# A change to a kernel

A Trainium2 kernel in Tile for eight cores. Each change is traced through the code before it is run; then its result is given, and at the end why.

## The inputs

From the reference program:

~~~python
D_MODEL = 1024
BATCH = 1
SEQ = 2048
DEPTH = 1
CHUNK = 64
D_MIX = D_MODEL
LRU_WIDTH = D_MIX // 2
LRU_HEADS = 8
LRU_HEAD_DIM = LRU_WIDTH // LRU_HEADS
CONV_WIDTH = 4
LRU_C = 8.0
POOL_WIDTH = D_MIX - LRU_WIDTH
POOL_WINDOWS = (2, 4, 8, 16)
POOL_GROUPS = len(POOL_WINDOWS)
POOL_GROUP_DIM = POOL_WIDTH // POOL_GROUPS
D_IN = 2 * LRU_WIDTH + POOL_WIDTH
D_FF = ((8 * D_MODEL // 3 + 255) // 256) * 256
EPS = 1e-6
kernel_name = "hybrid_rglru_multiscale_pool_swiglu"
_first_inputs = setup_float32
_narrow_inputs = setup_float32
~~~

The reference program's inputs, by name, type and shape, before any split over the cores:

~~~text
x: bfloat16 [1, 2048, 1024]
norm_mix_g: bfloat16 [1, 1024]
w_in: bfloat16 [1, 1024, 1536]
conv_w: bfloat16 [1, 4, 512]
conv_b: bfloat16 [1, 512]
gate_a_w: bfloat16 [1, 8, 64, 64]
gate_a_b: bfloat16 [1, 512]
gate_x_w: bfloat16 [1, 8, 64, 64]
gate_x_b: bfloat16 [1, 512]
lru_lambda: bfloat16 [1, 512]
pool_w: bfloat16 [1, 4, 128, 128]
pool_b: bfloat16 [1, 512]
pool_scale: bfloat16 [1, 512]
norm_lru_g: bfloat16 [1, 512]
norm_pool_g: bfloat16 [1, 512]
w_out: bfloat16 [1, 1024, 1024]
norm_ffn_g: bfloat16 [1, 1024]
ffn_w1: bfloat16 [1, 1024, 2816]
ffn_w3: bfloat16 [1, 1024, 2816]
ffn_w2: bfloat16 [1, 2816, 1024]
final_norm_g: bfloat16 [1024]
~~~

## The kernel

This version passes the check below.

~~~python
import numpy as np
import concourse.bass as bass
import concourse.tile as tile
from concourse import mybir
F32 = mybir.dt.float32
BF16 = mybir.dt.bfloat16
ACT = mybir.ActivationFunctionType
ALU = mybir.AluOpType
GROUPS = [list(range(8))]
P = 128
T = 256
HALO = 16
TH = T + HALO
D = 1024
KD = 8
FF = 2816
KF = 22
WINDOWS = (2, 4, 8, 16)
NCST = 1 + 64 + 96
def input_shard_spec():
    return {}
def _table():
    tab = np.zeros((8, P, NCST), np.float32)
    for pid in range(8):
        tab[pid, :, 0] = 1.0 if pid > 0 else 0.0
        pos = pid * T + np.arange(HALO)
        for g, w in enumerate(WINDOWS):
            tab[pid, :, 1 + g * 16:1 + (g + 1) * 16] = w / np.minimum(pos + 1, w)
        for t in range(4):
            for r in range(8):
                m = 1.0 if r < pid else 0.0
                c = t * 8 + r
                tab[pid, :, 65 + c] = 0.0 if r == 0 else m
                tab[pid, :, 97 + c] = 0.0 if r == 0 else 1.0 - m
                tab[pid, :, 129 + c] = m
    return tab
def kernel(tc, ins, outs):
    nc = tc.nc
    out = outs[0]
    x = ins["x"]
    pid = nc.sync.partition_id()
    ident_d = nc.inline_tensor(np.eye(P, dtype=np.float32), name="ident_tab")
    tab_d = nc.inline_tensor(_table(), name="core_tab")
    from contextlib import ExitStack
    with ExitStack() as st:
        wpool = st.enter_context(tc.sbuf_pool(name="wpool", bufs=1))
        cpool = st.enter_context(tc.sbuf_pool(name="cpool", bufs=1))
        early = ExitStack()
        lp = early.enter_context(tc.sbuf_pool(name="lp", bufs=1))
        ps = st.enter_context(tc.psum_pool(name="ps", bufs=4))
        acc_p = st.enter_context(tc.psum_pool(name="accp", bufs=1))
        def mm(shape, dt=F32, name="mm"):
            return ps.tile(shape, dt, name=name, tag="mm")
        xt = [cpool.tile([P, D], BF16, name=f"xt{t}") for t in range(2)]
        xh = cpool.tile([HALO, D], BF16, name="xh")
        xf = x[0]
        for t in range(2):
            nc.sync.dma_start(out=xt[t][:], in_=xf[bass.ds(pid * T + t * P, P), :])
        hoff = (pid + 7) % 8 * T + (T - HALO)
        nc.sync.dma_start(out=xh[:], in_=xf[bass.ds(hoff, HALO), :])
        prm = cpool.tile([64, P], BF16, name="prm")
        rows = {}
        r0 = 0
        for nm, n in (("conv_w", 16), ("conv_b", 4), ("gate_a_b", 4), ("gate_x_b", 4), ("lru_lambda", 4),
                      ("pool_b", 4), ("pool_scale", 4), ("norm_lru_g", 4), ("norm_pool_g", 4),
                      ("norm_mix_g", 8), ("norm_ffn_g", 8)):
            src = ins[nm][0]
            src = src.flatten() if len(src.shape) > 1 else src
            nc.gpsimd.dma_start(out=prm[r0:r0 + n, :], in_=src.rearrange("(n c) -> n c", c=P))
            rows[nm] = r0
            r0 += n
        ident_f = cpool.tile([P, P], F32, name="ident_f")
        nc.scalar.dma_start(out=ident_f[:], in_=ident_d[:, :])
        cst = cpool.tile([P, NCST], F32, name="cst")
        nc.sync.dma_start(out=cst[:], in_=tab_d[bass.ds(pid, 1), :, :].rearrange("o p c -> (o p) c"))
        w_in = [lp.tile([P, KD, 512], BF16, name=f"w_in{b}") for b in range(3)]
        for b in (0, 2, 1):
            nc.sync.dma_start(out=w_in[b][:], in_=ins["w_in"][0][:, b * 512:(b + 1) * 512].rearrange("(k p) c -> p k c", p=P))
        ga = cpool.tile([P, 4, P], BF16, name="ga")
        gx = cpool.tile([P, 4, P], BF16, name="gx")
        nc.gpsimd.memset(ga[:], 0.0)
        nc.gpsimd.memset(gx[:], 0.0)
        for gt, nm in ((ga, "gate_a_w"), (gx, "gate_x_w")):
            src = ins[nm][0].rearrange("(t e) i j -> e i t j", e=2)
            for e in range(2):
                nc.scalar.dma_start(out=gt[e * 64:(e + 1) * 64, :, e * 64:(e + 1) * 64], in_=src[e])
        pw = cpool.tile([P, 4, P], BF16, name="pw")
        nc.scalar.dma_start(out=pw[:], in_=ins["pool_w"][0].rearrange("g c d -> c g d"))
        w_out = wpool.tile([P, 8, D], BF16, name="w_out")
        nc.sync.dma_start(out=w_out[:], in_=ins["w_out"][0].rearrange("(k p) c -> p k c", p=P))
        fcol = [0, 256, 768, 1280, 1792, 2304, 2816]
        w1 = []
        w3 = []
        for i in range(6):
            a, b = fcol[i], fcol[i + 1]
            t1 = wpool.tile([P, KD, b - a], BF16, name=f"w1_{i}")
            t3 = wpool.tile([P, KD, b - a], BF16, name=f"w3_{i}")
            nc.sync.dma_start(out=t1[:], in_=ins["ffn_w1"][0][:, a:b].rearrange("(k p) c -> p k c", p=P))
            nc.sync.dma_start(out=t3[:], in_=ins["ffn_w3"][0][:, a:b].rearrange("(k p) c -> p k c", p=P))
            w1.append(t1)
            w3.append(t3)
        gfin = cpool.tile([P, D], BF16, name="gfin")
        nc.sync.dma_start(out=gfin[:], in_=ins["final_norm_g"][None, :].broadcast_to([P, D]))
        ident = cpool.tile([P, P], BF16, name="ident")
        nc.vector.tensor_copy(ident[:], ident_f[:])
        eps = cpool.tile([P, 1], F32, name="eps")
        nc.vector.memset(eps[:], 1e-6)
        ones = cpool.tile([P, 1], BF16, name="ones")
        nc.vector.memset(ones[:], 1.0)
        zeros = cpool.tile([P, T], F32, name="zeros")
        nc.vector.memset(zeros[:], 0.0)
        q25 = cpool.tile([P, 1], F32, name="q25")
        nc.vector.memset(q25[:], 0.25)
        ssx = cpool.tile([P, 3], F32, name="ssx")
        nc.vector.memset(ssx[:], 1.0)
        sq = cpool.tile([P, D], BF16, name="sqj")
        for t in range(2):
            nc.scalar.activation(sq[:], xt[t][:], ACT.Square, accum_out=ssx[:, t:t + 1])
        nc.scalar.activation(sq[:HALO, :], xh[:], ACT.Square, accum_out=ssx[:HALO, 2:3])
        rsx = cpool.tile([P, 3], F32, name="rsx")
        nc.scalar.activation(rsx[:], ssx[:], ACT.Sqrt, bias=eps[:], scale=1.0 / D)
        nc.vector.reciprocal(rsx[:], rsx[:])
        nc.vector.tensor_tensor(rsx[:, 2:3], rsx[:, 2:3], cst[:, 0:1], ALU.mult)
        prm_ps = mm([P, 64], BF16, "prm_ps")
        nc.tensor.transpose(prm_ps[:], prm[:], ident[:64, :64])
        pc = cpool.tile([P, 64], F32, name="pc")
        nc.vector.tensor_copy(pc[:], prm_ps[:])
        def col(nm, i):
            return pc[:, rows[nm] + i:rows[nm] + i + 1]
        def cols(nm, n):
            return pc[:, rows[nm]:rows[nm] + n]
        hT = lp.tile([P, KD, TH], BF16, name="hT")
        for t in (0, 1):
            xn = lp.tile([P, D], BF16, name="xn", tag="xn", bufs=2)
            nc.vector.tensor_scalar(xn[:], xt[t][:], rsx[:, t:t + 1], None, ALU.mult)
            tp = mm([P, KD, P], BF16, "tp")
            for k in range(KD):
                nc.tensor.transpose(tp[:, k, :], xn[:, k * P:(k + 1) * P], ident[:])
            nc.vector.tensor_tensor(hT[:, :, HALO + t * P:HALO + (t + 1) * P], tp[:],
                                    cols("norm_mix_g", 8).unsqueeze(2).broadcast_to([P, KD, P]), ALU.mult)
        xnh = lp.tile([HALO, D], BF16, name="xnh", tag="xn", bufs=2)
        nc.vector.tensor_scalar(xnh[:], xh[:], rsx[:HALO, 2:3], None, ALU.mult)
        tph = mm([P, KD, HALO], BF16, "tph")
        for k in range(KD):
            nc.tensor.transpose(tph[:, k, :], xnh[:, k * P:(k + 1) * P], ident[:HALO, :HALO])
        nc.vector.tensor_tensor(hT[:, :, 0:HALO], tph[:],
                                cols("norm_mix_g", 8).unsqueeze(2).broadcast_to([P, KD, HALO]), ALU.mult)
        sp = cpool.tile([P, 4], F32, name="sp")
        lamn = cpool.tile([P, 4], F32, name="lamn")
        nc.vector.tensor_scalar(lamn[:], cols("lru_lambda", 4), -1.0, None, ALU.mult)
        nab = cpool.tile([P, 4], F32, name="nab")
        nc.vector.tensor_tensor(nab[:], lamn[:], cols("lru_lambda", 4), ALU.min)
        ee = cpool.tile([P, 4], F32, name="ee")
        nc.scalar.activation(ee[:], nab[:], ACT.Exp)
        nc.scalar.activation(sp[:], ee[:], ACT.Ln, bias=1.0)
        nc.vector.scalar_tensor_tensor(sp[:], lamn[:], 0.0, sp[:], ALU.max, ALU.add)
        psp = cpool.tile([P, 4], F32, name="psp")
        nsp = cpool.tile([P, 4], F32, name="nsp")
        nc.vector.tensor_scalar(psp[:], sp[:], 4.0, None, ALU.mult)
        nc.vector.tensor_scalar(nsp[:], sp[:], -4.0, None, ALU.mult)
        hb = cpool.tile([P, 8], F32, name="hb")
        nc.vector.tensor_scalar(hb[:], pc[:, rows["gate_a_b"]:rows["gate_a_b"] + 8], 0.5, None, ALU.mult)
        pbs = cpool.tile([P, 4], F32, name="pbs")
        nc.vector.tensor_tensor(pbs[:], cols("pool_b", 4), cols("pool_scale", 4), ALU.mult)
        cdiag = lp.tile([P, 16, P], BF16, name="cdiag")
        for j in range(16):
            nc.vector.tensor_scalar(cdiag[:, j, :], ident[:], col("conv_w", j), None, ALU.mult)
        def u_tile(b, m, lo):
            u = mm([P, TH], F32, "u")
            for k in range(KD):
                nc.tensor.matmul(u[:, lo:], lhsT=w_in[b][:, k, m * P:(m + 1) * P], rhs=hT[:, k, lo:],
                                 start=(k == 0), stop=(k == KD - 1))
            return u
        ul = lp.tile([P, 4, TH], BF16, name="ul")
        xc = lp.tile([P, 4, T], BF16, name="xc")
        tr = lp.tile([P, 4, T], F32, name="tr")
        ti = lp.tile([P, 4, T], BF16, name="ti")
        aa = lp.tile([P, 4, T], F32, name="aa")
        qq = lp.tile([P, 4, T], F32, name="qq")
        ix = ti
        bb = qq
        hl = lp.tile([P, 4, T], F32, name="hl")
        gl = lp.tile([P, 4, T], BF16, name="gl")
        sr = lp.tile([P, 4], F32, name="sr")
        xch = lp.tile([P, 8], F32, name="xch")
        for m in range(4):
            u = u_tile(0, m, 0)
            nc.scalar.copy(ul[:, m, :], u[:])
            cv = mm([P, T], F32, "cv")
            for k in range(4):
                nc.tensor.matmul(cv[:], lhsT=cdiag[:, k * 4 + m, :], rhs=ul[:, m, HALO - 3 + k:HALO - 3 + k + T],
                                 start=(k == 0), stop=(k == 3))
            nc.vector.tensor_scalar(xc[:, m, :], cv[:], col("conv_b", m), None, ALU.add)
            gr = mm([P, 2, T], F32, "gr")
            nc.tensor.matmul(gr[:, 0, :], lhsT=ga[:, m, :], rhs=xc[:, m, :], start=True, stop=True)
            nc.tensor.matmul(gr[:, 1, :], lhsT=gx[:, m, :], rhs=xc[:, m, :], start=True, stop=True)
            nc.scalar.activation(tr[:, m, :], gr[:, 0, :], ACT.Tanh, bias=hb[:, m:m + 1], scale=0.5,
                                 accum_out=sr[:, m:m + 1])
            nc.scalar.activation(ti[:, m, :], gr[:, 1, :], ACT.Tanh, bias=hb[:, 4 + m:5 + m], scale=0.5)
            nc.scalar.activation(aa[:, m, :], tr[:, m, :], ACT.Exp, bias=nsp[:, m:m + 1], scale=nsp[:, m:m + 1])
            nc.scalar.activation(tr[:, m, :], tr[:, m, :], ACT.Tanh, bias=psp[:, m:m + 1], scale=psp[:, m:m + 1])
            nc.scalar.activation(qq[:, m, :], aa[:, m, :], ACT.Square)
            nc.vector.scalar_tensor_tensor(ix[:, m, :], ti[:, m, :], 1.0, xc[:, m, :], ALU.add, ALU.mult)
            nc.vector.scalar_tensor_tensor(qq[:, m, :], qq[:, m, :], 1.0, tr[:, m, :], ALU.add, ALU.mult)
        nc.vector.scalar_tensor_tensor(sr[:], sr[:], float(T), nsp[:], ALU.add, ALU.mult)
        nc.scalar.activation(xch[:, 0:4], sr[:], ACT.Exp)
        nc.scalar.activation(bb[:], qq[:], ACT.Sqrt, scale=0.25)
        for m in range(4):
            nc.vector.scalar_tensor_tensor(bb[:, m, :], bb[:, m, :], 0.5e-6, ix[:, m, :], ALU.max, ALU.mult)
            nc.vector.tensor_tensor_scan(hl[:, m, :], aa[:, m, :], bb[:, m, :], 0.0, ALU.mult, ALU.add)
        nc.vector.tensor_copy(xch[:, 4:8], hl[:, :, T - 1])
        xall = lp.tile([P, 8, 8], F32, name="xall")
        with tc.collective(replica_groups=GROUPS, shared_outs=[xall[:]], sems=1) as cc:
            (recv,) = cc.sems
            inc = cc.remote_dma_broadcast_einops(xall[:], xch[:], remote_sem=recv, repeat="R p f -> S p R f")
            cc.wait_inc(recv, inc, acquire=[xall[:]])
        up = lp.tile([P, 4, TH], BF16, name="up")
        yp = lp.tile([P, 4, T], BF16, name="yp")
        y2 = lp.tile([P, 8, T], BF16, name="y2")
        yg = lp.tile([P, 8, T], BF16, name="yg")
        for g in range(4):
            u = u_tile(2, g, 0)
            nc.scalar.copy(up[:, g, :], u[:])
            cur = up[:, g, :]
            sh = 1
            for lev in range(g + 1):
                nxt = lp.tile([P, TH], F32, name=f"s{g}_{lev}", tag="spool", bufs=2)
                lo = 2 * sh - 1
                nc.vector.tensor_tensor(nxt[:, lo:], cur[:, lo:], cur[:, lo - sh:TH - sh], ALU.add)
                cur = nxt[:]
                sh *= 2
            nc.vector.tensor_tensor(cur[:, HALO:2 * HALO], cur[:, HALO:2 * HALO], cst[:, 1 + g * 16:17 + g * 16], ALU.mult)
            pl = lp.tile([P, T], BF16, name="pl", bufs=2)
            nc.vector.scalar_tensor_tensor(pl[:], cur[:, HALO:], 1.0 / WINDOWS[g], up[:, g, HALO:], ALU.mult, ALU.subtract)
            pp = mm([P, T], F32, "pp")
            nc.tensor.matmul(pp[:], lhsT=pw[:, g, :], rhs=pl[:], start=True, stop=True)
            nc.scalar.activation(yp[:, g, :], pp[:], ACT.Identity, bias=pbs[:, g:g + 1], scale=col("pool_scale", g))
            nc.scalar.activation(y2[:, 4 + g, :], yp[:, g, :], ACT.Square)
            nc.vector.tensor_scalar(yg[:, 4 + g, :], yp[:, g, :], col("norm_pool_g", g), None, ALU.mult)
        for m in range(4):
            u = u_tile(1, m, HALO)
            nc.scalar.activation(gl[:, m, :], u[:, HALO:], ACT.Gelu_apprx_tanh)
        hr = cpool.tile([P, 2, D], F32, name="hr")
        def branch(base, src):
            stt = mm([P, 2], F32, "stt")
            for t in range(2):
                for k in range(4):
                    nc.tensor.matmul(stt[:, t:t + 1], lhsT=y2[:, base + k, t * P:(t + 1) * P], rhs=ones[:],
                                     start=(k == 0), stop=(k == 3))
            rs = cpool.tile([P, 2], F32, name=f"rs{base}")
            nc.scalar.activation(rs[:], stt[:], ACT.Sqrt, bias=eps[:], scale=1.0 / 512)
            nc.vector.reciprocal(rs[:], rs[:])
            acc = [[acc_p.tile([P, 512], F32, name=f"acc{t}{h}") for h in range(2)] for t in range(2)]
            for k in range(4):
                for t in range(2):
                    for h in range(2):
                        nc.tensor.matmul(acc[t][h][:], lhsT=yg[:, base + k, t * P:(t + 1) * P],
                                         rhs=w_out[:, base + k, h * 512:(h + 1) * 512], start=(k == 0), stop=(k == 3))
            for t in range(2):
                for h in range(2):
                    nc.vector.scalar_tensor_tensor(hr[:, t, h * 512:(h + 1) * 512], acc[t][h][:], rs[:, t:t + 1],
                                                   src(t, h), ALU.mult, ALU.add)
        branch(4, lambda t, h: xt[t][:, h * 512:(h + 1) * 512])
        ca = lp.tile([P, 4, 8], F32, name="ca")
        ch = lp.tile([P, 4, 8], F32, name="ch")
        cs = lp.tile([P, 4, 8], F32, name="cs")
        v = lambda a: a.rearrange("p (t r) -> p t r", t=4)
        nc.vector.tensor_tensor(ca[:], xall[:, :, 0:4].rearrange("p r t -> p t r"), v(cst[:, 65:97]), ALU.mult)
        nc.vector.tensor_tensor(ca[:], ca[:], v(cst[:, 97:129]), ALU.add)
        nc.vector.tensor_tensor(ch[:], xall[:, :, 4:8].rearrange("p r t -> p t r"), v(cst[:, 129:161]), ALU.mult)
        f = lambda a: a[:].rearrange("p t r -> p (t r)")
        nc.vector.tensor_tensor_scan(f(cs), f(ca), f(ch), 0.0, ALU.mult, ALU.add)
        yl = lp.tile([P, 4, T], BF16, name="yl")
        for m in range(4):
            nc.vector.tensor_tensor_scan(hl[:, m, :], aa[:, m, :], bb[:, m, :], cs[:, m, 7:8], ALU.mult, ALU.add)
            nc.vector.tensor_tensor(yl[:, m, :], hl[:, m, :], gl[:, m, :], ALU.mult)
            nc.scalar.activation(y2[:, m, :], yl[:, m, :], ACT.Square)
            nc.vector.tensor_scalar(yg[:, m, :], yl[:, m, :], col("norm_lru_g", m), None, ALU.mult)
        branch(0, lambda t, h: hr[:, t, h * 512:(h + 1) * 512])
        early.close()
        late = st.enter_context(tc.sbuf_pool(name="late", bufs=1, reuse_waits="tile"))
        w2 = []
        for i in range(2):
            t2 = late.tile([P, 11, D], BF16, name=f"w2_{i}")
            nc.sync.dma_start(out=t2[:], in_=ins["ffn_w2"][0][i * 1408:(i + 1) * 1408, :].rearrange("(k p) c -> p k c", p=P))
            w2.append(t2)
        ssf = cpool.tile([P, 2], F32, name="ssf")
        rsf = cpool.tile([P, 2], F32, name="rsf")
        h2T = late.tile([P, KD, T], BF16, name="h2T")
        for t in range(2):
            nc.scalar.activation(sq[:], hr[:, t, :], ACT.Square, accum_out=ssf[:, t:t + 1])
            nc.scalar.activation(rsf[:, t:t + 1], ssf[:, t:t + 1], ACT.Sqrt, bias=eps[:], scale=1.0 / D)
            nc.vector.reciprocal(rsf[:, t:t + 1], rsf[:, t:t + 1])
            hn = late.tile([P, D], BF16, name=f"hn{t}")
            nc.vector.tensor_scalar(hn[:], hr[:, t, :], rsf[:, t:t + 1], None, ALU.mult)
            tp = mm([P, KD, P], BF16, "tp2")
            for k in range(KD):
                nc.tensor.transpose(tp[:, k, :], hn[:, k * P:(k + 1) * P], ident[:])
            nc.vector.tensor_tensor(h2T[:, :, t * P:(t + 1) * P], tp[:],
                                    cols("norm_ffn_g", 8).unsqueeze(2).broadcast_to([P, KD, P]), ALU.mult)
        ff = late.tile([P, KF, T], BF16, name="ff")
        for m in range(KF):
            ci = max(i for i in range(6) if fcol[i] <= m * P)
            o = m * P - fcol[ci]
            g = mm([P, T], F32, "g")
            u = mm([P, T], F32, "u3")
            for k in range(KD):
                nc.tensor.matmul(g[:], lhsT=w1[ci][:, k, o:o + P], rhs=h2T[:, k, :], start=(k == 0), stop=(k == KD - 1))
            for k in range(KD):
                nc.tensor.matmul(u[:], lhsT=w3[ci][:, k, o:o + P], rhs=h2T[:, k, :], start=(k == 0), stop=(k == KD - 1))
            sg = late.tile([P, T], F32, name="sg", bufs=2)
            nc.scalar.activation(sg[:], g[:], ACT.Silu)
            nc.vector.tensor_tensor(ff[:, m, :], sg[:], u[:], ALU.mult)
        ssg = cpool.tile([P, 2, 2], F32, name="ssg")
        rsg = cpool.tile([P, 2], F32, name="rsg")
        for t in range(2):
            acc = [acc_p.tile([P, 512], F32, name=f"acc{t}{h}") for h in range(2)]
            for k in range(KF):
                for h in range(2):
                    nc.tensor.matmul(acc[h][:], lhsT=ff[:, k, t * P:(t + 1) * P],
                                     rhs=w2[k // 11][:, k % 11, h * 512:(h + 1) * 512], start=(k == 0), stop=(k == KF - 1))
            for h in range(2):
                nc.vector.tensor_tensor(hr[:, t, h * 512:(h + 1) * 512], hr[:, t, h * 512:(h + 1) * 512], acc[h][:], ALU.add)
                nc.scalar.activation(sq[:, h * 512:(h + 1) * 512], hr[:, t, h * 512:(h + 1) * 512], ACT.Square,
                                     accum_out=ssg[:, t, h:h + 1])
            nc.vector.tensor_tensor(ssg[:, t, 0:1], ssg[:, t, 0:1], ssg[:, t, 1:2], ALU.add)
            nc.scalar.activation(rsg[:, t:t + 1], ssg[:, t, 0:1], ACT.Sqrt, bias=eps[:], scale=1.0 / D)
            nc.vector.reciprocal(rsg[:, t:t + 1], rsg[:, t:t + 1])
            ob = late.tile([P, D], BF16, name=f"ob{t}")
            nc.vector.scalar_tensor_tensor(ob[:], hr[:, t, :], rsg[:, t:t + 1], gfin[:], ALU.mult, ALU.mult)
            oall = nc.dram_tensor(f"oall{t}", [8, P, D], BF16)
            with tc.collective(replica_groups=GROUPS, shared_outs=[oall[:, :, :]], sems=1) as cc:
                (recv,) = cc.sems
                inc = cc.remote_dma_broadcast_einops(oall[:, :, :], ob[:], remote_sem=recv, repeat="R p f -> S R p f")
                cc.wait_inc(recv, inc, acquire=[oall[:, :, :]])
            nc.sync.dma_start(out=out[0].rearrange("(r t p) f -> t r p f", r=8, t=2)[t], in_=oall[:, :, :])
~~~

## The check

Each version is built for the chip and then run in the instruction-level simulator with its race detector on. The run must end, and the outputs must be finite and agree with the reference within bounds. A version can fail by a data race, a semaphore race, a deadlock, NaN or inf, wrong values, a read of memory that it has not written, or a refusal by the build. The simulator fills memory that was never written with NaN and refuses most reads of bytes that still belong to an earlier tile. Tile gives a tile its slot at its first write; tiles of one tag take their slots in the order in which the code first writes them, while other ready work may be reordered; a deadlock over slots is found when the kernel is built. The race detector takes semaphore waits and drains, with what follows from them, as order. Queue order serves between TensorE's matmuls and transposes, except in the row-tile case below; on another engine it does not order a compute instruction's write after an earlier compute instruction's read, whatever the distance. It also counts as data races, when nothing orders them, two engines on one PSUM bank and 32-partition quadrant, reads included; two matmuls from different row tiles of one tiling mode into one bank and quadrant; and two Pool instructions in which different Q7 cores both read or both write the same 16 partitions, the cores being counted from each operand's start partition. A wait on an engine's compute instruction covers its earlier compute instructions. Most reads of SBUF or PSUM bytes last written under another tensor's name are refused, padding included.

## Change 1, to the kernel above

~~~diff
--- before.py
+++ after.py
@@ -2,6 +2,8 @@
 import concourse.bass as bass
 import concourse.tile as tile
 from concourse import mybir
+from concourse.libnrt import PhysicalAddress, logical_to_physical_core_id
+from concourse.kernels.custom_comms.operand import get_peer_info
 F32 = mybir.dt.float32
 BF16 = mybir.dt.bfloat16
 ACT = mybir.ActivationFunctionType
@@ -34,6 +36,23 @@
                 tab[pid, :, 97 + c] = 0.0 if r == 0 else 1.0 - m
                 tab[pid, :, 129 + c] = m
     return tab
+def _route(arm):
+    base = arm.logical - arm.logical % 8
+    ph = logical_to_physical_core_id(base, arm.node_id_4, trn_type="TRN2")
+    dst = PhysicalAddress.from_phys(ph, node_id=arm.pa.node_id)
+    peer = get_peer_info(arm.pa, dst)
+    assert dst.rid == arm.pa.rid
+    m, keep = peer.peer_dma_mask, 0
+    for e in range(16):
+        if m >> e & 1 and bin(keep).count("1") < 8:
+            keep |= 1 << e
+    assert bin(keep).count("1") == 8
+    return arm.logical % 8, peer.peer_pid, peer.peer_routing_id, keep
+def _send(tc, cc, i, dst, src):
+    for arm in tc.SwitchCoreId([mybir.EngineType.Pool], n=512):
+        rank, pnc, rid, mask = _route(arm)
+        cc.remote_dma(dst[:, rank, :], src, remote_sem=cc.sems[i], pid=pnc, routing_id=rid, dma_engine_mask=mask)
+    cc.wait_inc(cc.sems[i], 64, acquire=[dst])
 def kernel(tc, ins, outs):
     nc = tc.nc
     out = outs[0]
@@ -91,12 +110,14 @@
         fcol = [0, 256, 768, 1280, 1792, 2304, 2816]
         w1 = []
         w3 = []
+        w13 = []
         for i in range(6):
             a, b = fcol[i], fcol[i + 1]
-            t1 = wpool.tile([P, KD, b - a], BF16, name=f"w1_{i}")
-            t3 = wpool.tile([P, KD, b - a], BF16, name=f"w3_{i}")
-            nc.sync.dma_start(out=t1[:], in_=ins["ffn_w1"][0][:, a:b].rearrange("(k p) c -> p k c", p=P))
-            nc.sync.dma_start(out=t3[:], in_=ins["ffn_w3"][0][:, a:b].rearrange("(k p) c -> p k c", p=P))
+            t13 = wpool.tile([P, 2, KD, b - a], BF16, name=f"w13_{i}")
+            w13.append(t13)
+            t1, t3 = t13[:, 0], t13[:, 1]
+            nc.sync.dma_start(out=t1, in_=ins["ffn_w1"][0][:, a:b].rearrange("(k p) c -> p k c", p=P))
+            nc.sync.dma_start(out=t3, in_=ins["ffn_w3"][0][:, a:b].rearrange("(k p) c -> p k c", p=P))
             w1.append(t1)
             w3.append(t3)
         gfin = cpool.tile([P, D], BF16, name="gfin")
@@ -313,24 +334,23 @@
             nc.vector.tensor_tensor(ff[:, m, :], sg[:], u[:], ALU.mult)
         ssg = cpool.tile([P, 2, 2], F32, name="ssg")
         rsg = cpool.tile([P, 2], F32, name="rsg")
-        for t in range(2):
-            acc = [acc_p.tile([P, 512], F32, name=f"acc{t}{h}") for h in range(2)]
-            for k in range(KF):
+        oall = [w13[1 + t][:].rearrange("p a k c -> p (a k c)").rearrange("p (r f) -> p r f", r=8) for t in range(2)]
+        orow = out[0].rearrange("(r t p) f -> t p r f", r=8, t=2)
+        with tc.collective(replica_groups=GROUPS, shared_outs=oall, sems=2) as cc:
+            for t in range(2):
+                acc = [acc_p.tile([P, 512], F32, name=f"acc{t}{h}") for h in range(2)]
+                for k in range(KF):
+                    for h in range(2):
+                        nc.tensor.matmul(acc[h][:], lhsT=ff[:, k, t * P:(t + 1) * P],
+                                         rhs=w2[k // 11][:, k % 11, h * 512:(h + 1) * 512], start=(k == 0), stop=(k == KF - 1))
                 for h in range(2):
-                    nc.tensor.matmul(acc[h][:], lhsT=ff[:, k, t * P:(t + 1) * P],
-                                     rhs=w2[k // 11][:, k % 11, h * 512:(h + 1) * 512], start=(k == 0), stop=(k == KF - 1))
-            for h in range(2):
-                nc.vector.tensor_tensor(hr[:, t, h * 512:(h + 1) * 512], hr[:, t, h * 512:(h + 1) * 512], acc[h][:], ALU.add)
-                nc.scalar.activation(sq[:, h * 512:(h + 1) * 512], hr[:, t, h * 512:(h + 1) * 512], ACT.Square,
-                                     accum_out=ssg[:, t, h:h + 1])
-            nc.vector.tensor_tensor(ssg[:, t, 0:1], ssg[:, t, 0:1], ssg[:, t, 1:2], ALU.add)
-            nc.scalar.activation(rsg[:, t:t + 1], ssg[:, t, 0:1], ACT.Sqrt, bias=eps[:], scale=1.0 / D)
-            nc.vector.reciprocal(rsg[:, t:t + 1], rsg[:, t:t + 1])
-            ob = late.tile([P, D], BF16, name=f"ob{t}")
-            nc.vector.scalar_tensor_tensor(ob[:], hr[:, t, :], rsg[:, t:t + 1], gfin[:], ALU.mult, ALU.mult)
-            oall = nc.dram_tensor(f"oall{t}", [8, P, D], BF16)
-            with tc.collective(replica_groups=GROUPS, shared_outs=[oall[:, :, :]], sems=1) as cc:
-                (recv,) = cc.sems
-                inc = cc.remote_dma_broadcast_einops(oall[:, :, :], ob[:], remote_sem=recv, repeat="R p f -> S R p f")
-                cc.wait_inc(recv, inc, acquire=[oall[:, :, :]])
-            nc.sync.dma_start(out=out[0].rearrange("(r t p) f -> t r p f", r=8, t=2)[t], in_=oall[:, :, :])
+                    nc.vector.tensor_tensor(hr[:, t, h * 512:(h + 1) * 512], hr[:, t, h * 512:(h + 1) * 512], acc[h][:], ALU.add)
+                    nc.scalar.activation(sq[:, h * 512:(h + 1) * 512], hr[:, t, h * 512:(h + 1) * 512], ACT.Square,
+                                         accum_out=ssg[:, t, h:h + 1])
+                nc.vector.tensor_tensor(ssg[:, t, 0:1], ssg[:, t, 0:1], ssg[:, t, 1:2], ALU.add)
+                nc.scalar.activation(rsg[:, t:t + 1], ssg[:, t, 0:1], ACT.Sqrt, bias=eps[:], scale=1.0 / D)
+                nc.vector.reciprocal(rsg[:, t:t + 1], rsg[:, t:t + 1])
+                ob = late.tile([P, D], BF16, name=f"ob{t}")
+                nc.vector.scalar_tensor_tensor(ob[:], hr[:, t, :], rsg[:, t:t + 1], gfin[:], ALU.mult, ALU.mult)
+                _send(tc, cc, t, oall[t], ob[:])
+                nc.sync.dma_start(out=orow[t], in_=oall[t])
~~~

### Trace

1. The diff, hunk by hunk.
 - Imports: `PhysicalAddress`, `logical_to_physical_core_id`, `get_peer_info`.
 - New `_route`: per core arm, computes a destination, a slot rank and an eight-bit engine mask.
 - New `_send`: a Pool switch over core ids, one `cc.remote_dma` per arm on `cc.sems[i]`, then `cc.wait_inc(cc.sems[i], 64, acquire=[dst])`.
 - Weights: `w1_i` and `w3_i` become halves of `w13_i`, shape [128, 2, 8, b-a], in `wpool`.
 - Tail: the DRAM tensors `oall0` and `oall1` go. `oall[t]` is now a view of `w13[1 + t]`. One collective with `sems=2` encloses both trips. The broadcast becomes `_send`. The output DMA reads SBUF through `oall[t]` and writes through `orow[t]`.

2. Weight tiles. With `fcol = [0, 256, 768, ...]`, chunk 0 is 256 columns wide and chunks 1 to 5 are 512 wide. `w13_0` takes 2*8*256*2 = 8192 bytes per partition, and the others take 16384 each. The two old tiles of chunk 1 took 8192 each, so the sum is unchanged. `t1 = t13[:, 0]` has shape [128, 8, 512], so `w1[ci][:, k, o:o + P]` still has three indices. At m=0, ci=0 and o=0. At m=2, ci=1 and o=0. At m=21, m*P = 2688, ci=5 and o = 2688-2304 = 384, ending at 512. Each half is written by its own DMA before the matmuls read it. Closed.

3. Gather view. `w13[1]` holds 2*8*512 = 8192 elements per partition. "p a k c -> p (a k c)" is contiguous, and r=8 gives f=1024, which equals D. `dst[:, rank, :]` is [128, 1024], the shape of `ob[:]`. Rank 0 covers elements 0 to 1023 and rank 7 covers 7168 to 8191. Partitions remain dim 0, as the Trainium skill's SBUF page requires of an SBUF operand.

4. Output order. `orow = out[0].rearrange("(r t p) f -> t p r f", r=8, t=2)`, so `orow[t]` is [128, 8, 1024], matching `oall[t]`. Rank 3, t=1, p=5 maps to row 3*256 + 128 + 5 = 901, which is the row core 3 computed for that partition. The map is right where all eight slots are filled.

5. Could a peer overwrite chunk 1 or 2 while this core still multiplies with it? Chunk 1 is read for m=2 to 5 and chunk 2 for m=6 to 9. Both views are declared in `shared_outs=oall`, and the FFN loop precedes the collective in program order. The collective has ready signals for which its peers wait, and Tile tracks the earlier accessors of these tiles. The declared buffers let it place the signal after those reads. The exact internal edge is not printed, and no visible line contradicts it.

6. Accumulation. The matmuls keep k=0 as start and k=21 as stop. Tags `acc00`, `acc01`, `acc10`, `acc11` are four one-bank slots, and the `mm` tag has four, so eight banks stay in use. Moving the loop inside the collective alters no operand: t=0 uses `acc00` and `acc01`, and t=1 uses `acc10` and `acc11`. Square still writes `ssg[:, t, h:h + 1]` before the add on VectorE reads both, with Tile generating the wait. Closed.

7. Who receives? The line is `base = arm.logical - arm.logical % 8`, then `ph = logical_to_physical_core_id(base, ...)`, then `dst = PhysicalAddress.from_phys(ph, ...)`. For logical 0, base is 0. For logical 3, base is 0. For logical 7, base is 0. The peer info names that one destination, and its `peer_pid` and `peer_routing_id` go into `cc.remote_dma(..., pid=pnc, routing_id=rid, ...)`. Each arm therefore issues one transfer, to the first core of the group. No loop over destinations exists in `_send`.

8. Is the count of 64 consistent on that first core? `keep` takes the lowest eight set bits of the peer mask, and the assertion fixes eight. The Trainium skill's DMA page says each participating engine's last descriptor posts +1. On that count a sender adds 8, and eight senders, the self-send included, add 64. Whether this call adds anything beyond the masked engines is not printed. The constant agrees with eight senders to one receiver.

9. What does core 3 see? The switch is closed before `cc.wait_inc(cc.sems[i], 64, acquire=[dst])`, which has the indentation of the `for`, not of its body. The wait is thus in every core's program. For i=0, core 3's `sems[0]` would need 64 increments. The senders are cores 0 to 7, and step 7 sends all of them to core 0. Core 3 receives 0 of 64, as do cores 1, 2 and 4 to 7. Core 0 receives 64.

10. Could another line raise the semaphore on cores 1 to 7? The collective opens with `sems=2`; the only users are `_send` with i=0 and i=1, on distinct semaphores. The removed `remote_dma_broadcast_einops` with "R p f -> S R p f" was the line that delivered every rank's tile to every core, and its returned `inc` was the awaited amount. Its replacement returns none and fans out nowhere. The second trip does not help either, since `sems[1]` has the same single receiver. So the wait for t=0 on seven cores has no producer in the printed lines.

11. What depends on it? `nc.sync.dma_start(out=orow[t], in_=oall[t])` reads the acquired view, so on those cores the store cannot be released. If a core did get past the wait, its `oall[0]` would still hold FFN weights, and its output would be wrong as well. The Trainium skill's hang page lists an unsatisfiable semaphore wait as a usual cause of a kernel hang.

12. Remaining operands. `ob0` and `ob1` are separate tiles, fully written before `_send` reads them. The remote DMA moves SBUF to SBUF with equal dtypes, and the Pool engine only issues it, so no PSUM operand is involved.

13. Weighing. Layout, space, slots and banks close. The reuse of weights rests on the declared shared buffers. The unconditional wait for 64 on cores that receive 0 is met on every schedule wherever all eight cores execute the program. It ranks above any possible race. The remaining doubt is whether the builder or the simulator supplies arrivals per receiving core in some way that is not printed. The forecast is a hang at the first output gather.

Verdict before the run: it deadlocks (chance of passing: 27 in 100).

### Result

The version deadlocked.

~~~text
concourse.bass_interp.DeadlockException: Deadlock detected!
 Core 2 deadlocked waiting for Sem102 (collective_1_88), sem=0 is_ge 64 in instruction I-5834
 Core 2 deadlocked waiting for Sem97 (barrier_Pool_Activation_PE_DVE_SP_release), sem=0 is_ge 1 in instruction I-4202
~~~

## Trying a fix

Steps 7, 9 and 10 found the fault. In the message, core 2 waits for at least 1 on Sem102 (collective_1_88), which stays at sem=0: `_route` sends everything to core `base`. The repair addresses all eight cores, making eight senders times 8 engines equal 64 per receiver.

~~~diff
--- before.py
+++ after.py
@@ -37,7 +37,7 @@
                 tab[pid, :, 129 + c] = m
     return tab
-def _route(arm):
+def _route(arm, j):
     base = arm.logical - arm.logical % 8
-    ph = logical_to_physical_core_id(base, arm.node_id_4, trn_type="TRN2")
+    ph = logical_to_physical_core_id(base + j, arm.node_id_4, trn_type="TRN2")
     dst = PhysicalAddress.from_phys(ph, node_id=arm.pa.node_id)
     peer = get_peer_info(arm.pa, dst)
@@ -51,6 +51,7 @@
 def _send(tc, cc, i, dst, src):
     for arm in tc.SwitchCoreId([mybir.EngineType.Pool], n=512):
-        rank, pnc, rid, mask = _route(arm)
-        cc.remote_dma(dst[:, rank, :], src, remote_sem=cc.sems[i], pid=pnc, routing_id=rid, dma_engine_mask=mask)
+        for j in range(8):
+            rank, pnc, rid, mask = _route(arm, j)
+            cc.remote_dma(dst[:, rank, :], src, remote_sem=cc.sems[i], pid=pnc, routing_id=rid, dma_engine_mask=mask)
     cc.wait_inc(cc.sems[i], 64, acquire=[dst])
 def kernel(tc, ins, outs):
~~~

Each core now sends its slice to all eight cores, itself included, always into the slot of its own rank. Every slot is filled, and each receiver should gain 8 from each of eight senders, hence 64. SBUF space is unchanged. The risks are eight times as many sends in 512 arms, and a destination whose peer mask has fewer than eight engines, which the assertion would refuse. Both look less likely than a pass. Chance of passing: 68 in 100.

The patched version passed the check.

The pass confirms that 64 increments reach every core once each sends to all eight; the patched version was not run on a chip. The patch cures the fault and gives up the gather with a single receiver, for eight sends per arm. The statement before the patch that core 2 "waits for at least 1 on Sem102" is false: that wait is for 64, and the 1 belongs to Sem97. Eight increments per sender rested on code not printed; the pass supports it.

## Why change 1 failed

The rule, from the tools' settled facts: a count announced by `cc.wait_inc` must really arrive on that core, since the later store of `oall[t]` and the kernel's end wait for it. Before the change, the broadcast reached every core and returned the `inc` that was announced, so delivery and count agreed. A chip would hang too: nothing there raises that semaphore on cores 1 to 7 either.

The trace in hindsight. Steps 7 to 10 decided it, and step 10's point holds that no printed line supplies the missing arrivals. Step 9 is false in "The wait is thus in every core's program" as a reading of the call: `cc.wait_inc` executes nothing, and the later store or the kernel's end waits. Step 11 names the store correctly. Step 8 left the increments per sender open; the patched version, in which every core needs 64 from eight senders, supports 8 per sender. Step 5 guessed at ready signals not printed; the pass, now with remote writes into every core's `w13`, supports the reuse in the simulator only. Step 11's second fault, weights left in `oall`, goes with the first, since all eight slots are now filled on every core.

To carry over. When the sends of a collective change, check on each core that the count announced by `cc.wait_inc` really arrives there. An announcement binds every core that runs it, so one outside the switch arms also binds the cores that receive nothing.
